# Second block's attention phase: overlay layout, load order on the SP and GpSimd queues, and the split of the tile-0 query projection around the first expert loop

A Trainium2 kernel in raw Bass, reviewed for correctness before it was run.

## The reference

~~~python
import math
import jax, jax.numpy as jnp
from jax import lax
import numpy as np
D_MODEL = 1024
BATCH = 1
SEQ = 256
DEPTH = 1
BRANCH_W = D_MODEL // 2
POOL_WINDOWS = (2, 4, 8, 16)
N_POOL_GROUPS = len(POOL_WINDOWS)
POOL_GROUP_W = BRANCH_W // N_POOL_GROUPS
DILATED_GROUPS = ((128, 1), (512, 4), (2048, 16))
N_ATT_GROUPS = len(DILATED_GROUPS)
HEAD_DIM = 64
HEADS_PER_GROUP = BRANCH_W // HEAD_DIM
N_ATT_HEADS = N_ATT_GROUPS * HEADS_PER_GROUP
QKV_W = N_ATT_HEADS * HEAD_DIM
Q_BLOCK = 128
NUM_BUCKETS = 32
MAX_DISTANCE = 1024
IN_W = 2 * BRANCH_W + 3 * QKV_W + BRANCH_W + 2 * D_MODEL
RMS_EPS = 1e-6
NEG_INF = -1e30
def _rmsnorm(x, g):
    xf = x.astype(jnp.float32)
    r = lax.rsqrt(jnp.mean(xf * xf, axis=-1, keepdims=True) + RMS_EPS)
    return (xf * r).astype(x.dtype) * g
def _t5_bucket(rel):
    nb = NUM_BUCKETS // 2
    ret = (rel > 0).astype(jnp.int32) * nb
    n = jnp.abs(rel)
    max_exact = nb // 2
    nf = jnp.maximum(n, 1).astype(jnp.float32)
    large = max_exact + (jnp.log(nf / max_exact) / math.log(MAX_DISTANCE / max_exact)
                         * (nb - max_exact)).astype(jnp.int32)
    large = jnp.minimum(large, nb - 1)
    return ret + jnp.where(n < max_exact, n, large)
def _multiscale_pool(u, w_pool, pool_scale):
    B, S, _ = u.shape
    ug = u.reshape(B, S, N_POOL_GROUPS, POOL_GROUP_W)
    cs = jnp.cumsum(ug.astype(jnp.float32), axis=1)
    cs = jnp.concatenate([jnp.zeros_like(cs[:, :1]), cs], axis=1)
    pos = jnp.arange(S, dtype=jnp.int32)[:, None]
    half = jnp.array([w // 2 for w in POOL_WINDOWS], dtype=jnp.int32)[None, :]
    lo = jnp.maximum(pos - half, 0)
    hi = jnp.minimum(pos + half - 1, S - 1)
    gidx = jnp.arange(N_POOL_GROUPS, dtype=jnp.int32)[None, :]
    win_sum = cs[:, hi + 1, gidx] - cs[:, lo, gidx]
    count = (hi - lo + 1).astype(jnp.float32)[None, :, :, None]
    pooled = (win_sum / count).astype(u.dtype) - ug
    mixed = jnp.einsum('bsgc,gcd->bsgd', pooled, w_pool)
    return mixed.reshape(B, S, BRANCH_W) * pool_scale
def _dilated_attention(q, k, v, rel_bias):
    B, S = q.shape[0], q.shape[1]
    n_blocks = S // Q_BLOCK
    scale = 1.0 / math.sqrt(HEAD_DIM)
    cfg = []
    for g, (window, dil) in enumerate(DILATED_GROUPS):
        n_side = window // (2 * dil)
        offs = jnp.arange(-n_side, n_side + 1, dtype=jnp.int32) * dil
        bias = rel_bias[_t5_bucket(offs)][:, g * HEADS_PER_GROUP:(g + 1) * HEADS_PER_GROUP]
        cfg.append((offs, bias.T.astype(jnp.float32), k[:, :, g], v[:, :, g]))
    def block(i):
        s0 = i * Q_BLOCK
        qpos = s0 + jnp.arange(Q_BLOCK, dtype=jnp.int32)
        qb = lax.dynamic_slice_in_dim(q, s0, Q_BLOCK, axis=1).astype(jnp.float32) * scale
        lses, outs = [], []
        for g, (offs, bias, kg_all, vg_all) in enumerate(cfg):
            nk = offs.shape[0]
            kpos = qpos[:, None] + offs[None, :]
            valid = (kpos >= 0) & (kpos < S)
            kidx = jnp.clip(kpos, 0, S - 1).reshape(-1)
            kg = jnp.take(kg_all, kidx, axis=1).reshape(B, Q_BLOCK, nk, HEADS_PER_GROUP, HEAD_DIM)
            vg = jnp.take(vg_all, kidx, axis=1).reshape(B, Q_BLOCK, nk, HEADS_PER_GROUP, HEAD_DIM)
            s = jnp.einsum('bqhd,bqkhd->bhqk', qb[:, :, g], kg.astype(jnp.float32))
            s = s + bias[None, :, None, :]
            s = jnp.where(valid[None, None], s, NEG_INF)
            lse = jax.nn.logsumexp(s, axis=-1)
            p = jnp.exp(s - lse[..., None])
            outs.append(jnp.einsum('bhqk,bqkhd->bqhd', p, vg.astype(jnp.float32)))
            lses.append(lse)
        wts = jax.nn.softmax(jnp.stack(lses, axis=0), axis=0)
        wts = jnp.transpose(wts, (0, 1, 3, 2))[..., None]
        out = jnp.sum(wts * jnp.stack(outs, axis=0), axis=0)
        return out.astype(q.dtype)
    o = lax.map(block, jnp.arange(n_blocks, dtype=jnp.int32))
    o = jnp.transpose(o, (1, 0, 2, 3, 4))
    return o.reshape(B, S, HEADS_PER_GROUP * HEAD_DIM)
def first_inputs(seed: int = 0) -> dict:
    key = jax.random.key(seed)
    ks = jax.random.split(key, 12)
    f32 = jnp.float32
    x = jax.random.normal(ks[0], (BATCH, SEQ, D_MODEL), f32)
    norm_gain = 1.0 + 0.05 * jax.random.normal(ks[1], (DEPTH, D_MODEL), f32)
    w_in = jax.random.normal(ks[2], (DEPTH, D_MODEL, IN_W), f32) * D_MODEL ** -0.5
    b_gate = 0.01 * jax.random.normal(ks[3], (DEPTH, 2, D_MODEL), f32)
    rel_bias = 0.5 * jax.random.normal(ks[4], (NUM_BUCKETS, N_ATT_HEADS), f32)
    w_pool = jax.random.normal(ks[5], (DEPTH, N_POOL_GROUPS, POOL_GROUP_W, POOL_GROUP_W), f32) * POOL_GROUP_W ** -0.5
    pool_scale = 1.0 + 0.1 * jax.random.normal(ks[6], (DEPTH, BRANCH_W), f32)
    w_proj_a = jax.random.normal(ks[7], (DEPTH, BRANCH_W, D_MODEL), f32) * BRANCH_W ** -0.5
    w_proj_b = jax.random.normal(ks[8], (DEPTH, BRANCH_W, D_MODEL), f32) * BRANCH_W ** -0.5
    w_out = jax.random.normal(ks[9], (DEPTH, D_MODEL, D_MODEL), f32) * D_MODEL ** -0.5
    final_gain = 1.0 + 0.05 * jax.random.normal(ks[10], (D_MODEL,), f32)
    return {"x": x, "norm_gain": norm_gain, "w_in": w_in, "b_gate": b_gate,
            "rel_bias": rel_bias, "w_pool": w_pool, "pool_scale": pool_scale,
            "w_proj_a": w_proj_a, "w_proj_b": w_proj_b, "w_out": w_out,
            "final_gain": final_gain}
def first_block(x, norm_gain, w_in, b_gate, rel_bias, w_pool, pool_scale,
              w_proj_a, w_proj_b, w_out, final_gain):
    B, S, D = x.shape
    splits = np.cumsum([BRANCH_W, BRANCH_W, QKV_W, QKV_W, QKV_W, BRANCH_W]).tolist()
    for l in range(DEPTH):
        h = _rmsnorm(x, norm_gain[l])
        z = h @ w_in[l]
        a_in, a_gate, q, k, v, b_gp, g_logits = jnp.split(z, splits, axis=-1)
        y_a = (_multiscale_pool(a_in, w_pool[l], pool_scale[l]) * jax.nn.silu(a_gate)) @ w_proj_a[l]
        shp = (B, S, N_ATT_GROUPS, HEADS_PER_GROUP, HEAD_DIM)
        att = _dilated_attention(q.reshape(shp), k.reshape(shp), v.reshape(shp), rel_bias)
        y_b = (att * jax.nn.silu(b_gp)) @ w_proj_b[l]
        gates = jax.nn.sigmoid(g_logits.reshape(B, S, 2, D) + b_gate[l])
        merged = gates[:, :, 0] * y_a + gates[:, :, 1] * y_b
        x = x + merged @ w_out[l]
    return _rmsnorm(x, final_gain)
DEPTH_2 = 2
N_MIXERS = 2
N_CONV_LAYERS = (DEPTH_2 + N_MIXERS - 1) // N_MIXERS
N_ATTN_LAYERS = DEPTH_2 // N_MIXERS
CONV_WIDTH = 3
N_HEADS = 16
N_KV_HEADS = 4
HEAD_DIM_2 = D_MODEL // N_HEADS
GROUP = N_HEADS // N_KV_HEADS
WINDOW = 128
BLOCK = 128
NEG_INF_2 = -1e30
N_BUCKETS = 32
MAX_DISTANCE_2 = 128
PEER_HEADS = 8
N_KEYS = 128
N_EXPERTS = N_KEYS * N_KEYS
PEER_TOPK = 16
QUERY_DIM = 256
SUB_DIM = QUERY_DIM // 2
PEER_CHUNK = 128
def _rmsnorm_2(x, g):
    xf = x.astype(jnp.float32)
    y = xf * lax.rsqrt(jnp.mean(xf * xf, axis=-1, keepdims=True) + RMS_EPS)
    return (y * g.astype(jnp.float32)).astype(x.dtype)
def _short_conv_mixer(x, w_in, w_conv, w_out):
    gate_b, gate_c, h = jnp.split(x @ w_in, 3, axis=-1)
    y = lax.conv_general_dilated(
        gate_c * h, w_conv[:, None, :].astype(h.dtype),
        window_strides=(1,), padding=((CONV_WIDTH // 2, CONV_WIDTH // 2),),
        dimension_numbers=("NWC", "WIO", "NWC"), feature_group_count=D_MODEL)
    return (gate_b * y) @ w_out
def _t5_bucket_2(rel):
    half = N_BUCKETS // 2
    max_exact = half // 2
    ret = jnp.where(rel > 0, half, 0)
    n = jnp.abs(rel)
    nf = jnp.maximum(n, 1).astype(jnp.float32)
    large = max_exact + (jnp.log(nf / max_exact) / math.log(MAX_DISTANCE_2 / max_exact)
                         * (half - max_exact)).astype(jnp.int32)
    large = jnp.minimum(large, half - 1)
    return ret + jnp.where(n < max_exact, n, large)
def _windowed_gqa(x, w_qkv, sink, w_o, rel_bias):
    bsz, s, _ = x.shape
    nb = s // BLOCK
    qkv = x @ w_qkv
    q = qkv[..., :N_HEADS * HEAD_DIM_2].reshape(bsz, nb, BLOCK, N_KV_HEADS, GROUP, HEAD_DIM_2)
    k = qkv[..., N_HEADS * HEAD_DIM_2:(N_HEADS + N_KV_HEADS) * HEAD_DIM_2].reshape(bsz, s, N_KV_HEADS, HEAD_DIM_2)
    v = qkv[..., (N_HEADS + N_KV_HEADS) * HEAD_DIM_2:].reshape(bsz, s, N_KV_HEADS, HEAD_DIM_2)
    def band(t):
        tp = jnp.pad(t, ((0, 0), (BLOCK, BLOCK), (0, 0), (0, 0)))
        tb = tp.reshape(bsz, nb + 2, BLOCK, N_KV_HEADS, HEAD_DIM_2)
        return jnp.concatenate([tb[:, :-2], tb[:, 1:-1], tb[:, 2:]], axis=2)
    kw, vw = band(k), band(v)
    scores = jnp.einsum("bnqhgd,bnkhd->bnhgqk", q, kw).astype(jnp.float32) / math.sqrt(HEAD_DIM_2)
    qi = jnp.arange(BLOCK)[:, None]
    kj = jnp.arange(3 * BLOCK)[None, :]
    rel = kj - BLOCK - qi
    bias = rel_bias[_t5_bucket_2(rel)].astype(jnp.float32)
    bias = jnp.transpose(bias, (2, 0, 1)).reshape(N_KV_HEADS, GROUP, BLOCK, 3 * BLOCK)
    kpos = jnp.arange(nb)[:, None] * BLOCK - BLOCK + jnp.arange(3 * BLOCK)[None, :]
    valid = (jnp.abs(rel) <= WINDOW)[None] & ((kpos >= 0) & (kpos < s))[:, None, :]
    logits = jnp.where(valid[None, :, None, None], scores + bias, NEG_INF_2)
    sink_logit = jnp.broadcast_to(sink.astype(jnp.float32).reshape(N_KV_HEADS, GROUP, 1, 1),
                                  logits.shape[:-1] + (1,))
    probs = jax.nn.softmax(jnp.concatenate([logits, sink_logit], axis=-1), axis=-1)[..., :-1]
    out = jnp.einsum("bnhgqk,bnkhd->bnqhgd", probs.astype(vw.dtype), vw)
    return out.reshape(bsz, s, N_HEADS * HEAD_DIM_2) @ w_o
def _peer(xn, w_q, subkeys, u_tab, v_tab):
    bsz, s, d = xn.shape
    t = xn.reshape(-1, d)
    n_tok = t.shape[0]
    q = (t @ w_q).reshape(n_tok, PEER_HEADS, 2, SUB_DIM)
    sc = jnp.einsum("thpd,hpnd->thpn", q, subkeys).astype(jnp.float32)
    sv, si = lax.top_k(sc, PEER_TOPK)
    cand = (sv[:, :, 0, :, None] + sv[:, :, 1, None, :]).reshape(n_tok, PEER_HEADS, PEER_TOPK * PEER_TOPK)
    cidx = (si[:, :, 0, :, None] * N_KEYS + si[:, :, 1, None, :]).reshape(n_tok, PEER_HEADS, PEER_TOPK * PEER_TOPK)
    top_v, pos = lax.top_k(cand, PEER_TOPK)
    idx = jnp.take_along_axis(cidx, pos, axis=-1)
    g = jax.nn.softmax(top_v, axis=-1)
    n_chunks = n_tok // PEER_CHUNK
    n_sel = PEER_HEADS * PEER_TOPK
    def expert_block(args):
        xc, ic, gc = args
        u = jnp.take(u_tab, ic, axis=0)
        h = jnp.einsum("cd,ced->ce", xc, u)
        a = gc.astype(xc.dtype) * jax.nn.gelu(h, approximate=False)
        return jnp.einsum("ce,ced->cd", a, jnp.take(v_tab, ic, axis=0))
    out = lax.map(expert_block, (t.reshape(n_chunks, PEER_CHUNK, d),
                                 idx.reshape(n_chunks, PEER_CHUNK, n_sel),
                                 g.reshape(n_chunks, PEER_CHUNK, n_sel)))
    return out.reshape(bsz, s, d)
def second_inputs(seed: int = 0) -> dict:
    key = jax.random.key(seed)
    ks = jax.random.split(key, 20)
    D = D_MODEL
    nrm = lambda k, shape, scale: jax.random.normal(k, shape, jnp.float32) * scale
    qkv_cols = (N_HEADS + 2 * N_KV_HEADS) * HEAD_DIM_2
    return {
        "x": nrm(ks[0], (BATCH, SEQ, D), 1.0),
        "conv_norm_g": 1.0 + nrm(ks[1], (N_CONV_LAYERS, D), 0.02),
        "conv_w_in": nrm(ks[2], (N_CONV_LAYERS, D, 3 * D), D ** -0.5),
        "conv_w": nrm(ks[3], (N_CONV_LAYERS, CONV_WIDTH, D), CONV_WIDTH ** -0.5),
        "conv_w_out": nrm(ks[4], (N_CONV_LAYERS, D, D), D ** -0.5),
        "attn_norm_g": 1.0 + nrm(ks[5], (N_ATTN_LAYERS, D), 0.02),
        "attn_w_qkv": nrm(ks[6], (N_ATTN_LAYERS, D, qkv_cols), D ** -0.5),
        "attn_sink": nrm(ks[7], (N_ATTN_LAYERS, N_HEADS), 0.5),
        "attn_w_o": nrm(ks[8], (N_ATTN_LAYERS, N_HEADS * HEAD_DIM_2, D), (N_HEADS * HEAD_DIM_2) ** -0.5),
        "rel_bias": nrm(ks[9], (N_BUCKETS, N_HEADS), 0.1),
        "ffn_norm_g": 1.0 + nrm(ks[10], (DEPTH_2, D), 0.02),
        "peer_w_q": nrm(ks[11], (DEPTH_2, D, PEER_HEADS * QUERY_DIM), D ** -0.5),
        "peer_subkeys": nrm(ks[12], (DEPTH_2, PEER_HEADS, 2, N_KEYS, SUB_DIM), SUB_DIM ** -0.5),
        "peer_u": nrm(ks[13], (DEPTH_2, N_EXPERTS, D), D ** -0.5),
        "peer_v": nrm(ks[14], (DEPTH_2, N_EXPERTS, D), D ** -0.5),
        "final_norm_g": 1.0 + nrm(ks[15], (D,), 0.02),
    }
def second_block(x, conv_norm_g, conv_w_in, conv_w, conv_w_out, attn_norm_g, attn_w_qkv,
              attn_sink, attn_w_o, rel_bias, ffn_norm_g, peer_w_q, peer_subkeys,
              peer_u, peer_v, final_norm_g):
    for i in range(DEPTH_2):
        j = i // N_MIXERS
        if i % N_MIXERS == 0:
            x = x + _short_conv_mixer(_rmsnorm_2(x, conv_norm_g[j]), conv_w_in[j], conv_w[j], conv_w_out[j])
        else:
            x = x + _windowed_gqa(_rmsnorm_2(x, attn_norm_g[j]), attn_w_qkv[j], attn_sink[j],
                                  attn_w_o[j], rel_bias)
        x = x + _peer(_rmsnorm_2(x, ffn_norm_g[i]), peer_w_q[i], peer_subkeys[i], peer_u[i], peer_v[i])
    return _rmsnorm_2(x, final_norm_g)
def setup_inputs(seed=0):
    out = dict(first_inputs(seed))
    for name, value in second_inputs(seed + 1).items():
        if name != "x":
            out[name + "_2"] = value
    return out
def reference(
    x, norm_gain, w_in, b_gate, rel_bias, w_pool, pool_scale, w_proj_a, w_proj_b, w_out,
    final_gain, conv_norm_g_2, conv_w_in_2, conv_w_2, conv_w_out_2, attn_norm_g_2, attn_w_qkv_2,
    attn_sink_2, attn_w_o_2, rel_bias_2, ffn_norm_g_2, peer_w_q_2, peer_subkeys_2, peer_u_2,
    peer_v_2, final_norm_g_2,
):
    x = first_block(
        x, norm_gain, w_in, b_gate, rel_bias, w_pool, pool_scale, w_proj_a, w_proj_b, w_out,
        final_gain,
    )
    return second_block(
        x, conv_norm_g_2, conv_w_in_2, conv_w_2, conv_w_out_2, attn_norm_g_2, attn_w_qkv_2,
        attn_sink_2, attn_w_o_2, rel_bias_2, ffn_norm_g_2, peer_w_q_2, peer_subkeys_2, peer_u_2,
        peer_v_2, final_norm_g_2,
    )
_drawn_inputs = setup_inputs
def setup_inputs(seed=0):
    import zlib
    import numpy as np
    out = dict(_drawn_inputs(seed))
    spreads = {}
    factors = {'b_gate': 8.0,
     'attn_norm_g_2': 8.0,
     'attn_sink_2': 8.0,
     'rel_bias_2': 8.0,
     'ffn_norm_g_2': 8.0,
     'peer_w_q_2': 3.716,
     'peer_subkeys_2': 3.732,
     'peer_u_2': 4.127,
     'peer_v_2': 3.7,
     'final_norm_g_2': 2.873}
    for name, (base, spread) in spreads.items():
        noise = np.random.default_rng([zlib.crc32(name.encode()), seed]).standard_normal(out[name].shape)
        drawn = base * np.exp(spread * noise) if base else spread * noise
        out[name] = __import__('jax').numpy.asarray(drawn.astype(out[name].dtype))
    for name, factor in factors.items():
        out[name] = (out[name] * factor).astype(out[name].dtype)
    return out
~~~

## The kernel before

This version passed the check below.

Parts that the change does not touch are left out, as marked.

~~~python
from contextlib import ExitStack
import numpy as np
import concourse.bass as bass
from concourse import mybir
F32 = mybir.dt.float32
U32 = mybir.dt.uint32
ALU = mybir.AluOpType
ACT = mybir.ActivationFunctionType
AX_X = mybir.AxisListType.X
P = 128
SEQ = 256
D = 1024
TILES = SEQ // P
KC = D // P
EPS = 1e-6
MASKED = -1e30
ONE = 1
LOWEST = -3e38
GUESS = float(0x5f3759df)
NEWTON = (-0.7162417485413143, 0.7348672461377994, -0.7937005259840998)
BRANCH = 512
A_IN, A_GATE, Q1, K1, V1, B_GATE, G_LOG = 0, 512, 1024, 2560, 4096, 5632, 6144
GROUPS = ((128, 1), (512, 4), (2048, 16))
NG = len(GROUPS)
HEADS1 = 8
HD = 64
POOL_GROUPS = 4
REL = 512
CLASSES = 4
CLASS = SEQ // CLASSES
ROWS1 = REL + 2 * 2 * CLASS
REACH = SEQ + 2
# ... lines 33 to 36 left out
PEER_HEADS = 8
NKEYS = 128
TOPK = 16
EXPERTS = NKEYS * NKEYS
UNITS = PEER_HEADS * TILES
GROUP = 2
RING = 8
RING_GROUPS = RING // GROUP
UNIT_GROUPS = TOPK // GROUP
PF_NORM, PF_CONV, PF_ATT, PF_POOL, PF_BG, PF_CW = 0, 8, 16, 24, 28, 44
PF_ALL = 68
C_ID, C_INV, C_IOTA = 0, 128, 1152
C_ALL = 1168
FILLS = ([3] * 4 + [1] * 9, [3] * 4 + [1] * 11, [3] * 4 + [1] + [2] * 2 + [1] * 6)
QUERY_FILLS = (((0, 10), (1, 11), (2, 10)), ((0, 12), (2, 12), (1, 14)))
FREED_BY = {(0, 10): ("queries", 6), (1, 11): ("queries", 7), (2, 10): ("queries", 8),
            (0, 11): ("q2", 3), (2, 11): ("q2", 4), (1, 12): ("kv2", 4)}
KV_FILL, Q_FILLS, OUT_FILL = (1, 12), ((0, 11), (2, 11)), (1, 13)
MIXER_FILLS = (((0, 7), (1, 7)), ((1, 10), (2, 9)))
PARTS = ((0, 0), (0, 0), (1, 0), (2, 0), (3, 0), (0, 1), (1, 1), (2, 1), (3, 1))
NPARTS = len(PARTS)
PART_SLOTS = {2: (1, 2, 3, 4), 3: (16, 17, 18, 19), 4: (23, 25, 27, 29), 5: (32, 34, 36, 38), 6: (41, 43, 45, 47),
              7: (50, 52, 54, 56), 8: (60, 62, 64, 66)}
QUERY_AT = {n: (part, m) for part, at_groups in PART_SLOTS.items() for m, n in enumerate(at_groups)}
QUERIES_OUT_AT = {at_groups[-1] + 1: part for part, at_groups in PART_SLOTS.items()}
KEYS_AT = {at_groups[-1] + 2: part for part, at_groups in PART_SLOTS.items()}
SCORES_OUT_AT = {at_groups[-1] + 3: part for part, at_groups in PART_SLOTS.items()}
OUT_AT, RESIDUAL_AT, NORM_AT, TURN_AT, TURNED_ACT_AT, TURNED_DVE_AT, CLEAR_AT = 5, 14, 15, 20, 21, 22, 30
TURN2_AT, TURNED2_AT, KV2_AT, KV2_OUT_AT, Q2_AT, Q2_OUT_AT = 80, 82, 84, 88, (88, 96), (97, 105)
NORMS = [(0, 0), (0, 1), (1, 0), (2, 0), (1, 1), (2, 1), (3, 0), (3, 1), (4, 0), (4, 1), (5, 0), (5, 1), (6, 0), (6, 1)]
def landed_value(b, use):
    return 16 * sum(FILLS[b][:use + 1])
def done_value(b, use):
    return sum(1 for u in range(use + 1) if (b, u) not in FREED_BY)
def step(norm, tile):
    return NORMS.index((norm, tile)) + 1
def buckets(rel, far):
    n = np.abs(rel)
    nf = np.maximum(n, 1).astype(np.float32)
    large = 8 + (np.log(nf / np.float32(8)) / np.float32(np.log(far / 8)) * np.float32(8)).astype(np.int32)
    return np.where(rel > 0, 16, 0) + np.where(n < 8, n, np.minimum(large, 15))
def bucket_table():
    rel = (SEQ - 1) - np.arange(REL)
    inside = np.abs(rel) < SEQ
    rows = []
# ... lines 82 to 96 left out
def build(nc, A, out):
    with ExitStack() as ctx:
        def sb(name, shape, dt=F32):
            return ctx.enter_context(nc.sbuf_tensor(name, shape, dt))
        def sem(name):
            return ctx.enter_context(nc.semaphore(name))
        bias_rows1 = nc.dram_tensor("bias_rows1", [HEADS1, ROWS1], F32)
        bias_rows2 = nc.dram_tensor("bias_rows2", [HEADS2, REL], F32)
        ps = [ctx.enter_context(nc.psum_tensor(f"ps{i}", [P, 1024], F32)) for i in range(4)]
# ... lines 106 to 145 left out
        PAD = 8
# ... lines 147 to 154 left out
        sig_b = at(24832, 4 * SEQ)
        yaT = at(25856, 4, SEQ)
        ybT = at(26880, 4, SEQ)
        prod_a = at(0, 4 * SEQ)
        prod_b = at(1024, 4 * SEQ)
        merged = at(2048, KC, SEQ)
        wpool = at(4096, 4, P)
        gate_c = at(4608, 4 * SEQ)
        cu = at(5632, 4, SEQ + 2)
        cacc = at(6664, 4, SEQ)
        cT = at(7688, KC, SEQ)
        ring = at(0, RING, 2 * D)
        pqT = at(16400, 2, 4, P)
        diag = at(17424, RING, P)
        w4 = at(18448, KC, 512)
        scores = at(24320, TILES, 2 * PEER_HEADS, NKEYS)
        cand = at(23040, TOPK * TOPK)
        onehot = at(23296, 2, TOPK, TOPK)
        top_v = at(23808, 2, TOPK)
        top_i = at(23840, 2, TOPK).bitcast(U32)
        sel_v = at(23872, TOPK)
        sel_p = at(23888, TOPK).bitcast(U32)
        sel_i = at(23904, TOPK).bitcast(U32)
        sel_j = at(23920, TOPK).bitcast(U32)
        key_ij = at(23936, 2, TOPK)
        expert = at(23968, 2, TOPK).bitcast(U32)
        gate_e = at(24000, TOPK)
        gate = at(24016, 2, TOPK)
        dot = at(24048, 2, TOPK)
        act_e = at(24080, 2, TOPK)
        coef = at(24112, 2, TOPK)
        SUBK = 28672
        subk = at(SUBK, 16, NKEYS)
        BIAS2 = SEQ + 1
        bias2 = (at(0, HEADS2, BIAS2), at(12288, HEADS2, BIAS2))
        w1 = at(4112, KC, 256)
        wo2 = at(8192, KC, 512)
        qT = at(18448, KC, SEQ)
        kT2 = at(20496, 2, SEQ)
        v2 = at(21008, TILES, 256)
        probT2 = at(21520, 2, 4 * P)
        prob2 = at(26368, 3, 2, BIAS2)
        zeros = at(28544, P)
        x_loaded = [sem(f"x_loaded{t}") for t in range(TILES)]
        const_loaded = sem("const_loaded")
        ident_loaded = sem("ident_loaded")
        param_loaded = sem("param_loaded")
        sinks_loaded = sem("sinks_loaded")
        rb_cleared = sem("rb_cleared")
        rb_loaded = sem("rb_loaded")
        pads_zero = sem("pads_zero")
        zeros_ready = sem("zeros_ready")
        rows_done = sem("rows_done")
# ... lines 208 to 211 left out
        hT4_done = sem("hT4_done")
        bias2_loaded = [sem(f"bias2_loaded{t}") for t in range(TILES)]
        w4_landed = sem("w4_landed")
        wo2_landed = sem("wo2_landed")
# ... lines 216 to 286 left out
        w_in = A["w_in"][0].rearrange("(k p) c -> p k c", p=P)
        def cols(w, first, n):
            return w.rearrange("(k p) c -> p k c", p=P)[:, :, first:first + n]
        TURNED_TO = ((psA, psB), (psC, psD), (psD, psB), (psC, psD), (psA, psB))
# ... lines 291 to 308 left out
        def _(sp):
# ... lines 310 to 313 left out
            def load_heads(i, b, first):
                sp.wait_ge(chunk_done[b], ONE + i)
                for g in range(NG):
                    at_col = i * P + first + g * 512
                    sp.dma_start(wbuf[:, b, :, g * P:(g + 1) * P], w_in[:, :, at_col:at_col + P]).then_inc(w_landed[b], 16)
            load_heads(0, 0, Q1)
            sp.dma_start(const[:, C_INV:C_ALL], A["const"][:, C_INV:C_ALL]).then_inc(const_loaded, 16)
            sp.dma_start(bucket[0:33], A["bucket"]).then_inc(const_loaded, 16)
            load_heads(0, 1, K1)
            load_heads(0, 2, V1)
            sp.dma_start(gain_row[:], A["final_gain"].partition_broadcast(P)).then_inc(gain_loaded, 16)
            for i in range(1, PAIRS1):
                for b, first in enumerate((Q1, K1, V1)):
                    load_heads(i, b, first)
            def load(b, use, src):
# ... lines 329 to 331 left out
                else:
                    sp.wait_ge(chunk_done[b], ONE + done_value(b, use - 1))
                sp.dma_start(wbuf[:, b], src).then_inc(w_landed[b], 16)
            load(0, 4, w_in[:, :, A_IN:A_IN + 512])
            load(1, 4, w_in[:, :, A_GATE:A_GATE + 512])
            load(2, 4, w_in[:, :, B_GATE:B_GATE + 512])
            for j in range(2):
                load(0, 5 + j, w_in[:, :, G_LOG + j * 512:G_LOG + (j + 1) * 512])
                load(1, 5 + j, w_in[:, :, G_LOG + D + j * 512:G_LOG + D + (j + 1) * 512])
                sp.wait_ge(chunk_done[2], ONE + 5 + j)
                sp.dma_start(wbuf[:, 2, 0:4], cols(A["w_proj_a"][0], j * 512, 512)).then_inc(w_landed[2], 16)
                sp.dma_start(wbuf[:, 2, 4:8], cols(A["w_proj_b"][0], j * 512, 512)).then_inc(w_landed[2], 16)
            load(0, 7, cols(A["w_out"][0], 0, 512))
            load(1, 7, cols(A["w_out"][0], 512, 512))
            for j in range(2):
                load(0, 8 + j, cols(A["conv_w_in_2"][0], j * 512, 512))
                load(1, 8 + j, cols(A["conv_w_in_2"][0], D + j * 512, 512))
                load(2, 7 + j, cols(A["conv_w_in_2"][0], 2 * D + j * 512, 512))
            load(1, 10, cols(A["conv_w_out_2"][0], 0, 512))
            load(2, 9, cols(A["conv_w_out_2"][0], 512, 512))
            sp.wait_ge(xn_done, step(1, 1))
            sp.dma_start(subk, A["subk"][0].rearrange("p (c n) -> p c n", c=16)).then_inc(subk_loaded, 16)
            sp.dma_start(gain_row[:], A["ffn_norm_g_2"][0].partition_broadcast(P)).then_inc(gain_loaded, 16)
            qkv = A["attn_w_qkv_2"]
            sp.dma_start(w4, cols(A["peer_w_q_2"][0], 3 * 512, 512)).then_inc(w4_landed, 16)
            for c, (b, use) in enumerate(QUERY_FILLS[0]):
                load(b, use, cols(A["peer_w_q_2"][0], c * 512, 512))
            sp.wait_ge(xn_done, step(3, 1))
            sp.dma_start(gain_row[:], A["ffn_norm_g_2"][1].partition_broadcast(P)).then_inc(gain_loaded, 16)
            load(*Q_FILLS[0], cols(qkv, 0, 512))
            load(*KV_FILL, cols(qkv, D, 512))
            load(*Q_FILLS[1], cols(qkv, 512, 512))
            sp.wait_ge(keys_done, NPARTS)
            sp.dma_start(subk, A["subk"][1].rearrange("p (c n) -> p c n", c=16)).then_inc(subk_loaded, 16)
            sp.wait_ge(ring_free, RING_GROUPS + UNITS * UNIT_GROUPS)
            sp.dma_start(wo2, cols(A["attn_w_o_2"], 512, 512)).then_inc(wo2_landed, 16)
            sp.dma_start(w1, cols(A["peer_w_q_2"][1], 0, 256)).then_inc(w1_landed, 16)
            load(*OUT_FILL, cols(A["attn_w_o_2"], 0, 512))
            for c in range(2):
                load(*QUERY_FILLS[1][c], cols(A["peer_w_q_2"][1], c * 512, 512))
            sp.wait_ge(av2_done, 16)
            sp.dma_start(w4, cols(A["attn_w_o_2"], 512, 512)).then_inc(w4_landed, 16)
            load(*QUERY_FILLS[1][2], cols(A["peer_w_q_2"][1], 2 * 512, 512))
            sp.wait_ge(out2_done, 1)
            sp.dma_start(w4, cols(A["peer_w_q_2"][1], 3 * 512, 512)).then_inc(w4_landed, 16)
            sp.wait_ge(xn_done, step(5, 1))
            sp.dma_start(gain_row[:], A["final_norm_g_2"].partition_broadcast(P)).then_inc(gain_loaded, 16)
            for t in range(TILES):
                sp.wait_ge(xn_done, step(6, t))
                sp.dma_start(out[t * P:(t + 1) * P], xn[:, t]).then_inc(out_stored, 16)
            sp.wait_ge(out_stored, 16 * TILES)
        @block.gpsimd
        def _(pool):
            for s in counts_from_one:
                pool.sem_inc(s, ONE)
            pool.sem_inc(ring_free, RING_GROUPS)
            nc.gpsimd.memset(rb[:], MASKED).then_inc(rb_cleared, 1)
            pool.wait_ge(rb_cleared, 1)
            pool.dma_start(rb[0:32, 0:24], A["rel_bias"]).then_inc(rb_loaded, 16)
            pool.dma_start(rb[0:32, 24:40], A["rel_bias_2"]).then_inc(rb_loaded, 16)
            pool.dma_start(sinks[:], A["attn_sink_2"][0].partition_broadcast(P)).then_inc(sinks_loaded, 16)
            pool.wait_ge(rows_copied, 2)
            pool.dma_start(bias_rows1.ap(), row1[0:HEADS1, :]).then_inc(rows_stored, 16)
            pool.dma_start(bias_rows2.ap(), row2[0:HEADS2]).then_inc(rows_stored, 16)
            pool.wait_ge(rows_stored, 32)
            for r in range(2):
                half = slice(r * CLASS, (r + 1) * CLASS)
# ... lines 399 to 405 left out
            nc.gpsimd.memset(uT[:], 0.0).then_inc(pads_zero, 1)
            pool.wait_ge(att1_done, 16)
            pool.dma_start(wpool, A["w_pool"][0].rearrange("g c d -> c g d")).then_inc(wpool_loaded, 16)
            nc.gpsimd.memset(cu[:], 0.0).then_inc(pads_zero, 1)
            def gathers(layer):
                if layer == 0:
                    for b, use in MIXER_FILLS[1]:
                        pool.wait_ge(chunk_done[b], ONE + use + 1)
                else:
                    pool.wait_ge(x_added, 7)
                for unit in range(UNITS * layer, UNITS * (layer + 1)):
                    pool.wait_ge(expert_ready, unit + 1)
                    for g in range(UNIT_GROUPS):
                        pool.wait_ge(ring_free, unit * UNIT_GROUPS + g + 1)
                        if unit == UNITS and g == RING_GROUPS - 1:
                            pool.wait_ge(max2_done, 2 * HEADS2)
                        pool.sem_inc(pool_waited, 1)
                        for e in range(g * GROUP, (g + 1) * GROUP):
                            pool.indirect_dma_start(ring[:, e % RING], None, A["peer_uv"],
                                                    bass.IndirectOffsetOnAxis(ap=expert[:, unit % 2, e:e + 1], axis=0))\
                                .then_inc(landed[e % RING], 16)
            gathers(0)
            pool.wait_ge(ring_free, RING_GROUPS + UNITS * UNIT_GROUPS)
            for t in range(TILES):
                pool.dma_start(bias2[t][:, :, 0:SEQ], bass.AP(bias_rows2, P * (1 - t), [[1, P], [REL, HEADS2], [1, SEQ]]))\
                    .then_inc(bias2_loaded[t], 16)
            gathers(1)
        @block.scalar
        def _(act):
            def norm(k, t):
                nc.scalar.activation(xn[:, t], x[:, t], ACT.Square, accum_out=sumsq[:, t:t + 1]).then_inc(sumsq_done, 1)
            def turned_out(n, t, gain):
                act.wait_ge(tile_turned, 2 * n + t + 1)
                src, to = tile_columns(n, t), slice(t * P, (t + 1) * P)
                if gain is None:
                    last = nc.scalar.activation(hT[:, 0:4, to], src[:, 0:4], ACT.Copy)
                else:
                    for c in range(4):
# ... lines 444 to 451 left out
            act.wait_ge(rows_done, 1)
            nc.scalar.activation(row1[0:HEADS1, :], psC[0:HEADS1, 0:ROWS1], ACT.Copy).then_inc(rows_copied, 1)
            nc.scalar.activation(row2[0:HEADS2], psD[0:HEADS2, 0:REL], ACT.Copy).then_inc(rows_copied, 1)
            for i in range(PAIRS1):
                act.wait_ge(chunk_done[0], ONE + i + 1)
# ... lines 457 to 492 left out
            for t in range(TILES):
                act.wait_ge(x_added, t + 1)
                norm(1, t)
                act.wait_ge(xn_done, step(1, t))
                norm(2, t)
                turned_out(1, t, PF_CONV)
# ... lines 499 to 518 left out
            def keys_out(t):
                to = slice(t * P, (t + 1) * P)
                act.wait_ge(kv2_done, 2 * t + 1)
                nc.scalar.activation(kT2[:, :, to], psA[:, 0:2 * P].rearrange("p (c t) -> p c t", c=2), ACT.Copy).then_inc(k2_copied, 1)
            def values_out(t):
                act.wait_ge(kv2_done, 2 * t + 2)
                nc.scalar.activation(v2[:, t], psA[:, 512:768], ACT.Copy).then_inc(v2_copied, 1)
            def peer(layer):
                base = UNITS * layer
                def mix(unit, g):
# ... lines 529 to 538 left out
                    act.wait_ge(coef_done, n + 1)
                    act.wait_ge(ring_free, n + 1)
                    for e in range(e0, e0 + GROUP):
                        nc.scalar.activation(diag[:, e % RING], ident, ACT.Copy, scale=coef[:, b, e:e + 1]).then_inc(diag_done, 1)
                for n in range(UNITS * UNIT_GROUPS):
                    v, g = n // UNIT_GROUPS, n % UNIT_GROUPS
# ... lines 545 to 579 left out
            def attend(t):
                def copy_probs(n):
                    act.wait_ge(probT2_done, n + 1)
                    if n > 1:
                        act.wait_ge(av2_done, n - 1)
                    nc.scalar.activation(probT2[:, n % 2], psD[:, 0:512], ACT.Copy).then_inc(probT2_copied, 1)
                def exp(n, a):
                    at_col = 2 * (n % 4) + a
# ... lines 588 to 610 left out
        def _(pe):
# ... lines 612 to 624 left out
            def mixer(n, t, j, src, halves=None):
                b, use = MIXER_FILLS[n][j]
                pe.wait_ge(w_landed[b], landed_value(b, use))
                for k in range(KC):
                    if halves is not None and k in (0, KC // 2):
# ... lines 630 to 636 left out
            def columns(dst, b, use, src=hT, k0=0, k1=KC, count=True):
                pe.wait_ge(w_landed[b], landed_value(b, use))
                for m in range(4):
                    for k in range(k0, k1):
# ... lines 641 to 645 left out
            for t in range(TILES):
                pe.wait_ge(xn_done, step(0, t))
                turn(0, t, xn)
            for t in range(TILES):
                turned_in(0, t)
            def project(dst, b, i):
                pe.wait_ge(w_landed[b], i * 48 + 48)
                for g in range(NG):
                    for k in range(KC):
# ... lines 655 to 657 left out
            def project_values(i):
                pe.wait_ge(w_landed[2], i * 48 + 48)
                pe.wait_ge(k1_copied, i + 1)
                pe.wait_ge(hT4_done, 1)
# ... lines 662 to 774 left out
            def conv_columns(b, dst, t, ms):
                pe.wait_ge(w_landed[b], landed_value(b, 8))
                for m in ms:
                    last = tile_product(dst, b, m, t)
                return last
            pe.wait_ge(xn_done, step(2, 0))
            turn(1, 0, xn)
            turned_in(1, 0)
            conv_columns(0, psA, 0, range(4))
            pe.wait_ge(x_added, 2)
            conv_columns(1, psB, 0, range(3))
            pe.wait_ge(xn_done, step(2, 1))
            turn(1, 1, xn)
            conv_columns(1, psB, 0, range(3, 4))
# ... lines 789 to 797 left out
            def query_weights(layer, part):
                c = PARTS[part][0]
                if layer and part == 0:
                    pe.wait_ge(w1_landed, 16)
                    return w1
                if c < 3:
                    b, use = QUERY_FILLS[layer][c]
                    pe.wait_ge(w_landed[b], landed_value(b, use))
                    return wbuf[:, b]
                pe.wait_ge(w4_landed, (16, 48)[layer])
# ... lines 808 to 846 left out
            def tile_values(t):
                b = KV_FILL[0]
                for k in range(KC):
                    last = mm(psA[:, 512:768], hT[:, k, t * P:(t + 1) * P], wbuf[:, b, k, 256:512], start=(k == 0), stop=(k == KC - 1))
                last.then_inc(kv2_done, 1)
            def tile_queries(dst, t, c, j):
                b, use = Q_FILLS[c]
                pe.wait_ge(w_landed[b], landed_value(b, use))
                for k in range(KC):
                    last = mm(dst[:, j * P:(j + 1) * P], wbuf[:, b, k, j * P:(j + 1) * P], hT[:, k, t * P:(t + 1) * P], start=(k == 0), stop=(k == KC - 1))
                if j == 3:
                    last.then_inc(q2_done, 1)
            def out_step(t, j, p):
                if t == 0:
                    w = (wbuf[:, OUT_FILL[0]], wo2)[j]
                else:
                    w = (wbuf[:, OUT_FILL[0]], w4)[j]
                return mm(ps[t][:, j * 512:(j + 1) * 512], hT[:, p, t * P:(t + 1) * P], w[:, p], start=(p == 0), stop=(p == KC - 1),
                          skip_group_check=True)
            def attend(t):
                def scores_of(n):
                    p = n % 8
                    if n > 1:
                        pe.wait_ge(max2_done, 2 * (n - 1))
                    for a in range(2):
                        rows = slice(a * HD, (a + 1) * HD)
                        last = mm(bank2(n, a)[:, 0:SEQ], qT[rows, p, t * P:(t + 1) * P], kT2[rows, p // 4], start=True, stop=True,
                                  skip_group_check=True)
                    last.then_inc(sc2_done, 1)
# ... lines 876 to 894 left out
                for p in range(8 + 4):
                    n = 8 * t + p
                    if p < 8:
                        scores_of(n)
                    if t == 0 and p == 1:
                        tile_values(1)
                    if 0 <= p - 2 < 8:
                        turn_probs(n - 2)
                    if p == 3:
                        pe.wait_ge(v2_copied, 2)
                    if 0 <= p - 3 < 8:
                        times_v(n - 3)
                    if t == 0 and p >= 4:
                        pe.wait_ge(att2_copied, p - 3)
                        if p == 4:
                            pe.wait_ge(w_landed[OUT_FILL[0]], landed_value(*OUT_FILL))
                            pe.wait_ge(wo2_landed, 16)
                        out_step(0, 0, p - 4)
                        last = out_step(0, 1, p - 4)
                        if p == 11:
                            last.then_inc(mixer_out, 1)
            def peer(layer):
                base = UNITS * layer
                def weighted(unit, t, g):
                    n = unit * UNIT_GROUPS + g
                    for e in range(g * GROUP, (g + 1) * GROUP):
                        pe.wait_ge(diag_done, unit * TOPK + e + 1)
                        for s in range(2):
                            last = mm(ps[t][:, s * 512:(s + 1) * 512], diag[:, e % RING],
                                      ring[:, e % RING, D + s * 512:D + (s + 1) * 512],
                                      start=False, stop=False, skip_group_check=True)
                    last.then_inc(ring_free, 1)
                for n in range(UNITS * UNIT_GROUPS):
                    v, g = n // UNIT_GROUPS, n % UNIT_GROUPS
                    weighted(base + v, v // PEER_HEADS, g)
                    if n in QUERY_AT and (layer or QUERY_AT[n][0] > 2):
                        if QUERY_AT[n] == (5, 0):
                            turned_in((2, 4)[layer], 1)
                        query_part(layer, *QUERY_AT[n])
                    if n in KEYS_AT and (layer or KEYS_AT[n] > 2):
                        keys(layer, KEYS_AT[n])
                    if layer and OUT_AT <= n < OUT_AT + 8:
                        j, first = (n - OUT_AT) // 4, (n - OUT_AT) % 4 * 2
                        if n == OUT_AT:
                            pe.wait_ge(att2_copied, 16)
                        if j:
                            pe.wait_ge(w4_landed, 32)
                        out_step(1, j, first)
                        last = out_step(1, j, first + 1)
                        if first == 6:
                            last.then_inc(out2_done if j else chunk_done[OUT_FILL[0]], 1)
                    if n == TURN_AT:
                        pe.wait_ge(x_added, (4, 8)[layer])
                        pe.wait_ge(xn_done, step(3 + 2 * layer, 1))
                        turn((2, 4)[layer], 1, xn)
                    if n == CLEAR_AT:
                        turned_in((2, 4)[layer], 1)
                        clear(1)
                    if layer == 0:
                        if n == TURN2_AT:
                            pe.wait_ge(xn_done, step(4, 0))
                            turn(3, 0, xn)
                        if n == KV2_AT:
                            pe.wait_ge(w_landed[KV_FILL[0]], landed_value(*KV_FILL))
                            turned_in(3, 0)
                            tile_keys(0, 0)
                        if n == KV2_AT + 1:
                            tile_keys(0, 1)
                        if n == KV2_AT + 2:
                            tile_values(0)
                        for c in range(2):
                            if Q2_AT[c] <= n < Q2_AT[c] + 8 and (n - Q2_AT[c]) % 2 == 0:
                                tile_queries(psC[:, c * 512:(c + 1) * 512], 0, c, (n - Q2_AT[c]) // 2)
            def query_part(layer, part, m):
                last, ends = queries(layer, part, m)
                if ends:
                    last.then_inc(queries_done, 1)
            mixer(1, 0, 0, cT, conv_done)
            mixer(1, 0, 1, cT, conv_done)
            mixer(1, 1, 0, cT)
            pe.wait_ge(x_added, 3)
            pe.wait_ge(xn_done, step(3, 0))
            turn(2, 0, xn)
            turned_in(2, 0)
            query_part(0, 0, 0)
            query_part(0, 0, 1)
            keys(0, 0)
            mixer(1, 1, 1, cT)
            query_part(0, 1, 2)
            query_part(0, 1, 3)
            clear(0)
            keys(0, 1)
            for m in range(4):
                query_part(0, 2, m)
            keys(0, 2)
            peer(0)
            pe.wait_ge(xn_done, step(4, 1))
            turn(3, 1, xn)
            turned_in(3, 1)
            pe.wait_ge(v2_copied, 1)
            tile_keys(1, 0)
            tile_keys(1, 1)
            pe.wait_ge(edges_zero, 1)
            pe.wait_ge(q2_copied, 2)
            pe.wait_ge(k2_copied, 2)
            attend(0)
            pe.wait_ge(probT2_copied, 8)
            for j in range(3):
                tile_queries(psD[:, 0:512], 1, 0, j)
            pe.wait_ge(x_added, 7)
            pe.wait_ge(xn_done, step(5, 0))
            turn(4, 0, xn)
            tile_queries(psD[:, 0:512], 1, 0, 3)
            turned_in(4, 0)
            query_part(1, 0, 0)
# ... lines 1010 to 1023 left out
        def _(dve):
# ... lines 1025 to 1037 left out
            def norm(k, t, gains, dst):
                dve.wait_ge(sumsq_done, step(k, t))
                m, y, z = meansq[:, t:t + 1], root[:, t:t + 1], rinv[:, t:t + 1]
                link(nc.vector.tensor_scalar(m, sumsq[:, t:t + 1], 1.0 / D, EPS, ALU.mult, ALU.add))
# ... lines 1042 to 1048 left out
                if gains is None:
                    nc.vector.tensor_scalar(dst[:, t], x[:, t], z, None, ALU.mult).then_inc(xn_done, 1)
                else:
                    dve.wait_ge(gain_loaded, 16 * gains)
                    nc.vector.scalar_tensor_tensor(out=dst[:, t], in0=x[:, t], scalar=z, in1=gain_row[:],
                                                   op0=ALU.mult, op1=ALU.mult).then_inc(xn_done, 1)
            def turned_out(n, t, gain):
                dve.wait_ge(tile_turned, 2 * n + t + 1)
# ... lines 1057 to 1063 left out
            def residual(n, t):
# ... lines 1065 to 1069 left out
                else:
                    dve.wait_ge(chunk_done[OUT_FILL[0]], ONE + done_value(*OUT_FILL))
                    dve.wait_ge(out2_done, 1)
                nc.vector.tensor_tensor(x[:, t], ps[t][:], x[:, t], ALU.add).then_inc(x_added, 1)
# ... lines 1074 to 1145 left out
            dve.wait_ge(sig_done, 2)
            nc.vector.tensor_tensor(gate_b, psC[:], sig_b, ALU.mult).then_inc(gates_done, 1)
            dve.wait_ge(gates_done, 2)
            dve.wait_ge(att1_turned, 1)
# ... lines 1150 to 1166 left out
            for t in range(TILES):
                residual(0, t)
                norm(1, t, 1, x)
                dve.wait_ge(xn_done, step(1, t))
                norm(2, t, None, xn)
                turned_out(1, t, PF_CONV)
# ... lines 1173 to 1191 left out
            def peer(layer, attend=None):
# ... lines 1193 to 1230 left out
                def topk_experts(v):
# ... lines 1232 to 1238 left out
                    if unit > 1:
                        dve.wait_ge(ring_free, RING_GROUPS + (unit - 1) * UNIT_GROUPS)
                    nc.vector.tensor_tensor(expert[:, unit % 2], key_ij[:, 0], key_ij[:, 1], ALU.add).then_inc(expert_ready, 1)
                def gates(v):
# ... lines 1243 to 1246 left out
                def dots(v, g):
                    unit = base + v
                    for e in range(g * GROUP, (g + 1) * GROUP):
                        dve.wait_ge(landed[e % RING], 16 * (unit * (TOPK // RING) + e // RING + 1))
                        last = nc.vector.tensor_tensor_reduce(out=ring[:, e % RING, 0:D], in0=xn[:, v // PEER_HEADS],
                                                              in1=ring[:, e % RING, 0:D], scale=1.0, scalar=0.0,
# ... lines 1253 to 1255 left out
                def tile_out(t):
                    dve.wait_ge(ring_free, RING_GROUPS + UNIT_GROUPS * (base + PEER_HEADS * (t + 1)))
                    nc.vector.tensor_tensor(x[:, t], ps[t][:], x[:, t], ALU.add).then_inc(x_added, 1)
                base = UNITS * layer
# ... lines 1260 to 1279 left out
                for n in range(UNITS * UNIT_GROUPS):
# ... lines 1281 to 1290 left out
                    if later and g == 3:
                        topk_onehots()
                    if later and g == 4:
                        topk_experts(v + 1)
                    if v == PEER_HEADS and g == 5:
                        tile_out(0)
                    if v == PEER_HEADS and g == 6:
                        norm((4, 6)[layer], 0, (None, 4)[layer], xn)
                    if later and g == 6:
                        gates(v + 1)
                    if n == RESIDUAL_AT:
                        residual(1 + layer, 1)
                    if n == NORM_AT:
                        norm(3 + 2 * layer, 1, 2 + layer, xn)
                    if n == TURNED_DVE_AT:
                        turned_out((2, 4)[layer], 1, None)
                    if layer == 0:
                        if n == TURNED2_AT:
                            turned_out(3, 0, PF_ATT)
                        for c in range(2):
                            if n == Q2_OUT_AT[c]:
                                queries2_out(0, c, psC)
                tile_out(1)
                norm((4, 6)[layer], 1, (None, 4)[layer], xn)
            def queries2_out(t, c, src):
                dve.wait_ge(q2_done, 2 * t + c + 1)
                rows = src[:, c * 512:(c + 1) * 512].rearrange("p (j t) -> p j t", j=4)
                nc.vector.tensor_scalar(qT[:, 4 * c:4 * c + 4, t * P:(t + 1) * P], rows[:, :, ::-1], HD ** -0.5, None, ALU.mult)\
                    .then_inc(q2_copied, 1)
            def attend(t):
                def row_max(n, a):
                    p, at_col = n % 8, 2 * (n % 4) + a
                    if a == 0:
                        dve.wait_ge(sc2_done, n + 1)
                        if n > 2:
                            dve.wait_ge(probT2_done, n - 2)
                    nc.vector.tensor_tensor_reduce(out=prob2[:, n % 3, a], in0=bank2(n, a)[:, 0:BIAS2],
                                                   in1=bias2[t][:, 8 * (p // 4) + 4 * a + p % 4], scale=-1.0, scalar=-LOWEST,
                                                   op0=ALU.add, op1=ALU.min, accum_out=small[:, 16 + at_col:17 + at_col])\
                        .then_inc(max2_done, 1)
# ... lines 1331 to 1338 left out
                def heads_out(n):
                    dve.wait_ge(av2_done, n + 1)
                    nc.vector.tensor_copy(hT[:, n % 8, t * P:(t + 1) * P], psD[:, 512:512 + P][:, ::-1]).then_inc(att2_copied, 1)
                dve.wait_ge(bias2_loaded[t], 16)
                for p in range(8 + 4):
                    n = 8 * t + p
                    if p >= 4:
                        heads_out(n - 4)
                    if p < 8:
                        row_max(n, 0)
                        row_max(n, 1)
                    if 0 <= p - 1 < 8:
                        normalise(n - 1)
            peer(0)
            turned_out(3, 1, PF_ATT)
            dve.wait_ge(sinks_loaded, 16)
            for t in range(TILES):
                nc.vector.tensor_copy(bias2[t][:, :, SEQ], sinks[:])
            for held in (psB, psC):
                last = nc.vector.memset(held[:].rearrange("p (a c) -> p a c", a=2)[:, :, SEQ:BIAS2], 0.0)
            last.then_inc(edges_zero, 1)
            dve.wait_ge(edges_zero, 1)
            attend(0)
            peer(1, attend)
def kernel(**inputs):
    import concourse.bacc as bacc
    from concourse.bass_utils import run_bass_kernel_spmd
# ... lines 1366 to 1383 left out
    aps = {n: nc.dram_tensor(f"in_{n}", a.shape, mybir.dt.from_np(a.dtype), kind="ExternalInput").ap()
           for n, a in arrays.items()}
    out = nc.dram_tensor("out", (SEQ, D), F32, kind="ExternalOutput").ap()
# ... lines 1387 to 1390 left out
~~~

## The change

The change shortens the gap between the first expert layer and the windowed attention. Both halves of the output projection for tile 0 get their own buffers in the idle gather ring, so this projection no longer waits for a `wbuf` slot. The second bias table is loaded from the SP queue beside the first one on GpSimd, and `w1` moves into the idle scores area. The last two column blocks of the tile-0 query projection, and their copy-out, move behind the expert loop to fill the wait for the next norm.

~~~diff
--- before.py
+++ after.py
@@ -61,9 +61,9 @@
 QUERIES_OUT_AT = {at_groups[-1] + 1: part for part, at_groups in PART_SLOTS.items()}
 KEYS_AT = {at_groups[-1] + 2: part for part, at_groups in PART_SLOTS.items()}
 SCORES_OUT_AT = {at_groups[-1] + 3: part for part, at_groups in PART_SLOTS.items()}
 OUT_AT, RESIDUAL_AT, NORM_AT, TURN_AT, TURNED_ACT_AT, TURNED_DVE_AT, CLEAR_AT = 5, 14, 15, 20, 21, 22, 30
-TURN2_AT, TURNED2_AT, KV2_AT, KV2_OUT_AT, Q2_AT, Q2_OUT_AT = 80, 82, 84, 88, (88, 96), (97, 105)
+TURN2_AT, TURNED2_AT, KV2_AT, KV2_OUT_AT, Q2_AT, Q2_OUT_AT = 80, 82, 84, 88, (88, 96), 97
 NORMS = [(0, 0), (0, 1), (1, 0), (2, 0), (1, 1), (2, 1), (3, 0), (3, 1), (4, 0), (4, 1), (5, 0), (5, 1), (6, 0), (6, 1)]
 def landed_value(b, use):
     return 16 * sum(FILLS[b][:use + 1])
 def done_value(b, use):
@@ -163,11 +163,11 @@
         cu = at(5632, 4, SEQ + 2)
         cacc = at(6664, 4, SEQ)
         cT = at(7688, KC, SEQ)
         ring = at(0, RING, 2 * D)
-        pqT = at(16400, 2, 4, P)
-        diag = at(17424, RING, P)
-        w4 = at(18448, KC, 512)
+        pqT = at(16416, 2, 4, P)
+        diag = at(17440, RING, P)
+        w4 = at(18464, KC, 512)
         scores = at(24320, TILES, 2 * PEER_HEADS, NKEYS)
         cand = at(23040, TOPK * TOPK)
         onehot = at(23296, 2, TOPK, TOPK)
         top_v = at(23808, 2, TOPK)
@@ -185,15 +185,15 @@
         coef = at(24112, 2, TOPK)
         SUBK = 28672
         subk = at(SUBK, 16, NKEYS)
         BIAS2 = SEQ + 1
-        bias2 = (at(0, HEADS2, BIAS2), at(12288, HEADS2, BIAS2))
-        w1 = at(4112, KC, 256)
-        wo2 = at(8192, KC, 512)
-        qT = at(18448, KC, SEQ)
-        kT2 = at(20496, 2, SEQ)
-        v2 = at(21008, TILES, 256)
-        probT2 = at(21520, 2, 4 * P)
+        bias2 = (at(0, HEADS2, BIAS2), at(12304, HEADS2, BIAS2))
+        wo2 = (at(4112, KC, 512), at(8208, KC, 512))
+        w1 = at(24320, KC, 256)
+        qT = at(18464, KC, SEQ)
+        kT2 = at(20512, 2, SEQ)
+        v2 = at(21024, TILES, 256)
+        probT2 = at(21536, 2, 4 * P)
         prob2 = at(26368, 3, 2, BIAS2)
         zeros = at(28544, P)
         x_loaded = [sem(f"x_loaded{t}") for t in range(TILES)]
         const_loaded = sem("const_loaded")
@@ -355,18 +355,20 @@
             qkv = A["attn_w_qkv_2"]
             sp.dma_start(w4, cols(A["peer_w_q_2"][0], 3 * 512, 512)).then_inc(w4_landed, 16)
             for c, (b, use) in enumerate(QUERY_FILLS[0]):
                 load(b, use, cols(A["peer_w_q_2"][0], c * 512, 512))
-            sp.wait_ge(xn_done, step(3, 1))
-            sp.dma_start(gain_row[:], A["ffn_norm_g_2"][1].partition_broadcast(P)).then_inc(gain_loaded, 16)
             load(*Q_FILLS[0], cols(qkv, 0, 512))
             load(*KV_FILL, cols(qkv, D, 512))
             load(*Q_FILLS[1], cols(qkv, 512, 512))
+            sp.wait_ge(ring_free, RING_GROUPS + UNITS * UNIT_GROUPS)
+            for c in range(2):
+                sp.dma_start(wo2[c], cols(A["attn_w_o_2"], c * 512, 512)).then_inc(wo2_landed, 16)
+            sp.dma_start(bias2[1][:, :, 0:SEQ], bass.AP(bias_rows2, 0, [[1, P], [REL, HEADS2], [1, SEQ]])).then_inc(bias2_loaded[1], 16)
+            sp.dma_start(w1, cols(A["peer_w_q_2"][1], 0, 256)).then_inc(w1_landed, 16)
+            sp.wait_ge(xn_done, step(3, 1))
+            sp.dma_start(gain_row[:], A["ffn_norm_g_2"][1].partition_broadcast(P)).then_inc(gain_loaded, 16)
             sp.wait_ge(keys_done, NPARTS)
             sp.dma_start(subk, A["subk"][1].rearrange("p (c n) -> p c n", c=16)).then_inc(subk_loaded, 16)
-            sp.wait_ge(ring_free, RING_GROUPS + UNITS * UNIT_GROUPS)
-            sp.dma_start(wo2, cols(A["attn_w_o_2"], 512, 512)).then_inc(wo2_landed, 16)
-            sp.dma_start(w1, cols(A["peer_w_q_2"][1], 0, 256)).then_inc(w1_landed, 16)
             load(*OUT_FILL, cols(A["attn_w_o_2"], 0, 512))
             for c in range(2):
                 load(*QUERY_FILLS[1][c], cols(A["peer_w_q_2"][1], c * 512, 512))
             sp.wait_ge(av2_done, 16)
@@ -425,11 +427,9 @@
                                                     bass.IndirectOffsetOnAxis(ap=expert[:, unit % 2, e:e + 1], axis=0))\
                                 .then_inc(landed[e % RING], 16)
             gathers(0)
             pool.wait_ge(ring_free, RING_GROUPS + UNITS * UNIT_GROUPS)
-            for t in range(TILES):
-                pool.dma_start(bias2[t][:, :, 0:SEQ], bass.AP(bias_rows2, P * (1 - t), [[1, P], [REL, HEADS2], [1, SEQ]]))\
-                    .then_inc(bias2_loaded[t], 16)
+            pool.dma_start(bias2[0][:, :, 0:SEQ], bass.AP(bias_rows2, P, [[1, P], [REL, HEADS2], [1, SEQ]])).then_inc(bias2_loaded[0], 16)
             gathers(1)
         @block.scalar
         def _(act):
             def norm(k, t):
@@ -857,9 +857,9 @@
                 if j == 3:
                     last.then_inc(q2_done, 1)
             def out_step(t, j, p):
                 if t == 0:
-                    w = (wbuf[:, OUT_FILL[0]], wo2)[j]
+                    w = wo2[j]
                 else:
                     w = (wbuf[:, OUT_FILL[0]], w4)[j]
                 return mm(ps[t][:, j * 512:(j + 1) * 512], hT[:, p, t * P:(t + 1) * P], w[:, p], start=(p == 0), stop=(p == KC - 1),
                           skip_group_check=True)
@@ -906,10 +906,9 @@
                         times_v(n - 3)
                     if t == 0 and p >= 4:
                         pe.wait_ge(att2_copied, p - 3)
                         if p == 4:
-                            pe.wait_ge(w_landed[OUT_FILL[0]], landed_value(*OUT_FILL))
-                            pe.wait_ge(wo2_landed, 16)
+                            pe.wait_ge(wo2_landed, 32)
                         out_step(0, 0, p - 4)
                         last = out_step(0, 1, p - 4)
                         if p == 11:
                             last.then_inc(mixer_out, 1)
@@ -936,8 +935,9 @@
                     if layer and OUT_AT <= n < OUT_AT + 8:
                         j, first = (n - OUT_AT) // 4, (n - OUT_AT) % 4 * 2
                         if n == OUT_AT:
                             pe.wait_ge(att2_copied, 16)
+                            pe.wait_ge(w_landed[OUT_FILL[0]], landed_value(*OUT_FILL))
                         if j:
                             pe.wait_ge(w4_landed, 32)
                         out_step(1, j, first)
                         last = out_step(1, j, first + 1)
@@ -962,9 +962,9 @@
                             tile_keys(0, 1)
                         if n == KV2_AT + 2:
                             tile_values(0)
                         for c in range(2):
-                            if Q2_AT[c] <= n < Q2_AT[c] + 8 and (n - Q2_AT[c]) % 2 == 0:
+                            if Q2_AT[c] <= n < Q2_AT[c] + (8, 4)[c] and (n - Q2_AT[c]) % 2 == 0:
                                 tile_queries(psC[:, c * 512:(c + 1) * 512], 0, c, (n - Q2_AT[c]) // 2)
             def query_part(layer, part, m):
                 last, ends = queries(layer, part, m)
                 if ends:
@@ -987,8 +987,10 @@
             for m in range(4):
                 query_part(0, 2, m)
             keys(0, 2)
             peer(0)
+            for j in (2, 3):
+                tile_queries(psC[:, 512:1024], 0, 1, j)
             pe.wait_ge(xn_done, step(4, 1))
             turn(3, 1, xn)
             turned_in(3, 1)
             pe.wait_ge(v2_copied, 1)
@@ -1306,11 +1308,10 @@
                         turned_out((2, 4)[layer], 1, None)
                     if layer == 0:
                         if n == TURNED2_AT:
                             turned_out(3, 0, PF_ATT)
-                        for c in range(2):
-                            if n == Q2_OUT_AT[c]:
-                                queries2_out(0, c, psC)
+                        if n == Q2_OUT_AT:
+                            queries2_out(0, 0, psC)
                 tile_out(1)
                 norm((4, 6)[layer], 1, (None, 4)[layer], xn)
             def queries2_out(t, c, src):
                 dve.wait_ge(q2_done, 2 * t + c + 1)
@@ -1349,8 +1350,9 @@
                         row_max(n, 1)
                     if 0 <= p - 1 < 8:
                         normalise(n - 1)
             peer(0)
+            queries2_out(0, 1, psC)
             turned_out(3, 1, PF_ATT)
             dve.wait_ge(sinks_loaded, 16)
             for t in range(TILES):
                 nc.vector.tensor_copy(bias2[t][:, :, SEQ], sinks[:])
~~~

## The check

The check is the build for the chip, then a run in the instruction-level simulator with its race detector on. The run must end, and the outputs must be finite and agree with the reference within bounds. The ways it can end:

A. it passes
B. a data race: two accesses to the same memory (SBUF, PSUM or DRAM) that nothing orders, a PSUM bank conflict among them
C. a semaphore race: a wait that different increments can meet, or an increment or clear that is not ordered with a wait and can change what the wait sees
D. deadlock or hang: instructions wait on each other for ever, whether the build finds the cycle, the simulator stops, or the run times out
E. NaN or inf turns up in an output or on the way
F. wrong values: finite, but they differ from the reference by more than the check allows
G. a read of memory that was never written or still holds another tile's data, or an access out of bounds
H. the build refuses the kernel: no space, an operand or instruction that the hardware rules do not allow, or a check of the builder such as low-precision accumulation
I. the chip stops the program with an error

## The review, before the run

**Overlay, in words per partition (`HEADS2` = 16).**
- `bias2[0]` is 0..4112, `wo2[0]` 4112..8208, `wo2[1]` 8208..12304 and `bias2[1]` 12304..16416.
- `pqT` then runs to 17440, `diag` to 18464 and `w4` to 22560.
- `qT`, `kT2`, `v2` and `probT2` take 2048+512+512+1024 = 4096 words from 18464, exactly the `w4` range as before.
- `cand` starts at 23040, so the 16-word shift meets no visible live buffer. A few overlay definitions are not shown; the neighbouring ones belong to the first block, which is finished before `w4` loads.

**`w1` over `scores` (least trusted).** `w1` is 24320..26368, all of `scores` tile 0, and stops where `prob2` begins.
- Its DMA follows `sp.wait_ge(ring_free, RING_GROUPS + UNITS * UNIT_GROUPS)`, which is 4+128. Every layer-0 top-k read precedes `expert_ready`, then the gathers, dots, `diag` and the PE increment.
- The next writer is the layer-1 copy-out of part 0's scores. That follows `keys(1,0)`, which PE runs after the part-0 queries, the only readers of `w1`.
- Part 1 reads `wbuf` through `QUERY_FILLS[1][0]`.

**Ring reuse in layer 1.**
- `gathers(1)` waits for `x_added` 7. The increments are two from the first block, two from the conv mixer and two from `tile_out`, then `residual(2,0)`. That last one needs `mixer_out`, after every `out_step(0, ...)`, so both `wo2` halves and `bias2[0]` have been read.
- `bias2[1]` lies only in ring slots 6 and 7 plus the 32 words behind the ring. Group 3 writes those slots and first waits `max2_done` 32, the last `row_max`. Group 2 ends at 12288, below 12304.

**`bias2[1]` from SP.** The source offset 0 equals the old `P * (1 - t)` at t = 1. GpSimd waits `rows_stored` 32 before its gathers, and those reach SP through `landed`, DVE, ACT, PE and `ring_free`, so the DRAM read is ordered. The DVE sink columns are index `SEQ`, disjoint from `0:SEQ`, and come after `tile_out(1)`. `bias2_loaded[1]` has one DMA and one wait of 16.

**Counts.** `wo2_landed` gets two increments of 16, and PE waits 32. This fits the Trainium skill's page "DMA: Bandwidth & Descriptors", under which only the full total proves that the data landed. The `OUT_FILL` wait moves to `n == OUT_AT`, before the first `out_step(1, 0, ...)`, the only remaining reader. `gain_loaded` keeps its order 16, 32, 48, 64.

**Queue order on SP.** The three `Q_FILLS`/`KV_FILL` loads stay ahead of the `ring_free` wait and need `queries_done` 6, 7 and 8, reached by slot 56. PE first needs them from slot 84. The gain and `subk` loads now come after `ring_free`; their first users are `norm(5, 0)` and `keys(1, 0)`, both past attention 0. `OUT_FILL` still waits `kv2_done` 4, reached at p = 1 of `attend(0)`. No cycle appears.

**Split query projection.** For c = 1 the bound `(8, 4)[c]` gives n = 96 and 98, so j = 0 and 1; the tail adds j = 2 and 3. `q2_done` still rises at j == 3, in the order (0,0), (0,1), (1,0), (1,1).
- `queries2_out(0, 1, psC)` waits for 2, and PE reaches that before waiting on anything DVE does later.
- `attend(0)` waits `q2_copied` 2.
- `turn(3, 1)` goes to `psD` and `tile_keys` to `psA`, so the second bank of `psC` is untouched while DVE reads it. PE reuses it only after `edges_zero`, which DVE sets later.
- The groups in that bank run one after another. A later start clears has_written bits but not data (page "PSUM — Partial Sum Buffer"), so finished blocks survive.
- `hT` tile 0 is next overwritten by `heads_out(0)`, after `av2_done`.

**Build and numerics.** `Q2_OUT_AT` is now an integer, and its visible user is updated. Shapes and arithmetic are unchanged.

A 85%, B 6%, C 1%, D 2%, E 1%, F 2%, G 1%, H 2%, I 0%.

Forecast: A

## The result

The version failed with a data race.

~~~text
RaceCondition: Single-core race (core 0)
WRITE(ps2) without proper synchronization with prior op READ(ps2) which is DVE instruction #1240, but this WRITE is only synchronized with DVE instructions through #1239.
Prior Instruction I-11226 : DVE TensorScalarPtr wait:S[q2_done]>=2 out=[dt.float32@arena_set+19488:[[30720, 128], [256, 4], [1, 128]]] in=[dt.float32@ps2_set+639:[[1024, 128], [128, 4], [-1, 128]], 0.125] op0=AluOpType.mult reverse0=False op1=AluOpType.bypass reverse1=False apply_transpose=False is_tensor_scalar_addr=False is_scalar_tensor_tensor=False is_tensor_tensor_scan=False negate_second_output=False  update:S[q2_copied]++1
Current Instruction I-11236 : DVE Memset out=[dt.float32@ps2_set+256:[[1024, 128], [512, 2]]] mode=Const constant=0  update:S[edges_zero]++1
  F
~~~

## The repair

A later version passed the same check. Against the failing version:

~~~diff
--- before.py
+++ after.py
@@ -1350,18 +1350,19 @@
                         row_max(n, 1)
                     if 0 <= p - 1 < 8:
                         normalise(n - 1)
             peer(0)
             queries2_out(0, 1, psC)
             turned_out(3, 1, PF_ATT)
             dve.wait_ge(sinks_loaded, 16)
             for t in range(TILES):
                 nc.vector.tensor_copy(bias2[t][:, :, SEQ], sinks[:])
+            dve.wait_ge(q2_copied, 2)
             for held in (psB, psC):
                 last = nc.vector.memset(held[:].rearrange("p (a c) -> p a c", a=2)[:, :, SEQ:BIAS2], 0.0)
             last.then_inc(edges_zero, 1)
             dve.wait_ge(edges_zero, 1)
             attend(0)
             peer(1, attend)
 def kernel(**inputs):
     import concourse.bacc as bacc
     from concourse.bass_utils import run_bass_kernel_spmd
~~~

## Why

**The fault.** The change moves the second tile-0 query copy out of the expert loop:

`queries2_out(0, 1, psC)`

It now sits directly behind `peer(0)` on the Vector engine. A few lines later the same engine runs

`last = nc.vector.memset(held[:].rearrange("p (a c) -> p a c", a=2)[:, :, SEQ:BIAS2], 0.0)`

for `psB` and `psC`. No semaphore wait between the two depends on the completion of the copy.

**The overlap.** The copy reads `ps2_set+639:[[1024, 128], [128, 4], [-1, 128]]`, which is four reversed blocks over columns 512 to 1023 of `psC`. Its output, `arena_set+19488`, equals 18464 + 4 * 256, so it starts at `qT` block 4 and covers blocks 4 to 7, the case t = 0, c = 1. With `SEQ` = 256 and `BIAS2` = 257 the memset writes one column per 512-column half: `ps2_set+256` with step 512, count 2, so columns 256 and 768. Column 768 is in the range just read (j = 2, last element after the reversal).

**Why the order stops at #1239.** `peer(0)` ends with the norm whose last instruction increments `xn_done`. The copy follows it and increments only `q2_copied`. Next, `turned_out(3, 1, PF_ATT)` waits for `tile_turned`. PE's `turn(3, 1, xn)` comes after `pe.wait_ge(xn_done, step(4, 1))`. That loop through PE proves that Vector work up to the norm is complete, and no more. The message's "only synchronized with DVE instructions through #1239", with the copy as #1240, fits this exactly. That #1239 is the norm's last instruction is inferred from the code. PE does wait for `q2_copied` 2, but nothing returns from that wait to the Vector engine before the memset.

**Why the earlier version passed.** There the copy ran at n = 105. Later Vector work, such as `topk_experts(v + 1)` at n = 108 (v = 13, g = 4), increments `expert_ready`. GpSimd waits for that, its gathers raise `landed`, and the Vector engine waits for `landed` before its dots. The expert loop thus ordered the copy before the memset as a side effect. Part of the loop's body is left out, so this is the visible chain and perhaps not the only one.

**The repair.** One line is added before the memsets:

`dve.wait_ge(q2_copied, 2)`

The first two increments of `q2_copied` come from `queries2_out(0, 0, psC)` and `queries2_out(0, 1, psC)`. The tile-1 copies need `q2_done` 3 or 4, and PE raises those only after `attend(0)`. The value 2 therefore means that the reported copy has completed. This is a true completion order, so it cures the race and does not merely silence the report. The `psB` memset did not need it, because the copy reads only `psC`.

The repaired version adds nothing else and passes. So the shifted overlay, `w1` over `scores`, the two `wo2` buffers, the `bias2[1]` load from SP, the moved `OUT_FILL` wait and the reordered SP queue have nothing to do with this failure.

**Not settled.** No numerical result of the failing version is shown, so no run shows whether its values would have been right.

## On a chip

Harm on a chip is unlikely but not excluded by anything shown. The Trainium skill's page "VectorE: DVE Perf Modes" says that the drain after each Vector instruction does not make a same-engine read after a write safe, and that in the cases it measured one intervening Vector instruction removed the stale read; here a write follows a read, with two `tensor_copy` instructions and the `psB` memset visibly in between. If the memset did overtake the read, one token's column in one `qT` block would become zero.

## The review in hindsight

The step that went wrong is "so the second bank of `psC` is untouched while DVE reads it. PE reuses it only after `edges_zero`, which DVE sets later." The review treated PE as the only later writer of that bank and took `edges_zero` as a signal. It did not look at the instruction that raises it. That instruction is itself a write into `psC`, by the engine that does the reading.

The line `for held in (psB, psC):` and the slice `SEQ:BIAS2` give columns 256 and 768, and 768 lies in the block range that `queries2_out(0, 1, psC)` reads. The next question was which wait on the Vector engine follows from `q2_copied`. The visible code has only PE's `pe.wait_ge(q2_copied, 2)`. The kernel's own habit pointed the same way: `dve.wait_ge(edges_zero, 1)` and `dve.wait_ge(gates_done, 2)` are Vector waits on semaphores that Vector instructions raise.

The counts and overlay ranges checked elsewhere in the review stand, and the repaired version supports them.

## What to carry to other kernels

When an instruction is moved out of a long loop to just behind it, list the waits that the loop gave it for nothing, and look for each later access to the same bytes, including those on the same engine. For each pair on the Vector engine, find an explicit drain between the two, or a wait that depends on the increment attached to the earlier instruction or to a later Vector compute instruction, not to a DMA or a sequencer-only instruction; program order did not count in this check. A wait that leads back only to the instruction before it, as `tile_turned` did through `xn_done`, falls one short.
